# A change to a kernel

A Trainium2 kernel in raw Bass. Each change is traced through the code before it is run; then its result is given, and at the end why.

## The inputs

From the reference program:

~~~python
D_MODEL = 1024
BATCH = 1
SEQ = 256
DEPTH = 2
GRID_W = 64
CTX_LEN = 256
N_MIXERS = 4
Q_BLOCK = 128
ROPE_BASE = 10000.0
EPS = 1e-6
NEG_INF = -1e30
GQA_HEADS = 16
GQA_KV_HEADS = 4
GQA_HEAD_DIM = 64
MLA_HEADS = 16
MLA_NOPE_DIM = 64
MLA_ROPE_DIM = 32
MLA_V_DIM = 64
MLA_Q_LORA = 384
MLA_KV_LORA = 256
DIFF_HEADS = 8
DIFF_HEAD_DIM = 64
NA_HEADS = 16
NA_HEAD_DIM = 64
NA_ROWS = 8
NA_COLS = 16
NA_QROWS = Q_BLOCK // GRID_W
FFN_DIM = 2816
N_EVEN = (DEPTH + 1) // 2
N_ODD = DEPTH // 2
MIX_WIDTH = 1024
A_GROUPS = 4
A_GROUP_DIM = 128
A_WIDTH = A_GROUPS * A_GROUP_DIM
CHUNK = 128
SGU_LN_EPS = 1e-5
B_HEADS = 8
B_HEAD_DIM = 64
B_WIDTH = B_HEADS * B_HEAD_DIM
DECAY_LORA = 64
ICLR_LORA = 64
GATE_LORA = 128
B_IN = 3 * B_WIDTH + DECAY_LORA + ICLR_LORA + GATE_LORA
RWKV_GN_EPS = 64e-5
IN0 = 2 * A_WIDTH + B_IN
C_HEADS = 8
C_KV_HEADS = 2
C_GROUP = C_HEADS // C_KV_HEADS
C_HEAD_DIM = 64
C_WIDTH = C_HEADS * C_HEAD_DIM
KV_WIDTH = C_KV_HEADS * C_HEAD_DIM
N_BRANCH = 3
def setup_inputs(seed=0):
    out = dict(first_inputs(seed))
    for name, value in second_inputs(seed + 1).items():
        if name != "x":
            out[name + "_2"] = value
    return out
def setup_inputs(seed=0):
    import zlib
    import numpy as np
    out = dict(_drawn_inputs(seed))
    spreads = {}
    factors = {'norm1_g': 5.851,
     'gqa_q_norm_g': 8.0,
     'gqa_k_norm_g': 8.0,
     'mla_q_norm_g': 8.0,
     'mla_kv_norm_g': 8.0,
     'rwkv_w2_2': 4.327,
     'nsa_cmp_pos_k_2': 19.951,
     'moe_router_b_2': 3.997,
     'sgu_ln_b_2': 7.167,
     'rwkv_gn_b_2': 2.767}
    for name, (base, spread) in spreads.items():
        noise = np.random.default_rng([zlib.crc32(name.encode()), seed]).standard_normal(out[name].shape)
        drawn = base * np.exp(spread * noise) if base else spread * noise
        out[name] = jnp.asarray(drawn.astype(out[name].dtype))
    for name, factor in factors.items():
        out[name] = (out[name] * factor).astype(out[name].dtype)
    return out
~~~

## The kernel

This version passes the check below. Parts that the changes do not touch are left out, as marked.

~~~python
import math
from contextlib import ExitStack
import numpy as np
import concourse.bass as bass
from concourse import mybir
F32 = mybir.dt.float32
F32R = mybir.dt.float32r
ALU = mybir.AluOpType
ACT = mybir.ActivationFunctionType
AX = mybir.AxisListType.X
SQRT = "sqrt_and_others"
SLOT = 2048
# ... lines 13 to 16 left out
CAP = 128
CRW = 1536
EPW = 33 * 8
class Signals:
    def __init__(self, nc, ctx, known):
        self.nc, self.ctx, self.known = nc, ctx, known
        self.sems, self.n, self.events = {}, {}, {}
# ... lines 24 to 27 left out
    def did(self, name, *events):
        self.n[name] = self.n.get(name, 0) + 1
        for ev in events:
            assert ev not in self.events, ev
            self.events[ev] = (name, self.n[name])
        return self.sem(name), 1
# ... lines 34 to 39 left out
    def at(self, *ev):
        if self.known is None:
            return None, 1
        return self.known[ev]
    def last(self, name):
        return name, self.n[name]
class Lane:
    def __init__(self, e, S):
        self.e, self.S, self.past = e, S, {}
    def wait_ge(self, name, v):
        if name is not None and self.past.get(name, 0) < v:
            self.e.wait_ge(self.S.sem(name), v)
            self.past[name] = v
    def mm(self, out, lhsT, rhs, start, stop):
        return self.e.matmul(out, lhsT, rhs, start=start, stop=stop)
# ... lines 55 to 58 left out
    def transpose(self, out, in_, ident):
        return self.e.transpose(out, in_, ident)
    def act(self, out, in_, func, **kw):
        return self.e.activation(out, in_, func, **kw)
    def stt(self, out, in0, s, in1, op0, op1):
        return self.e.scalar_tensor_tensor(out=out, in0=in0, scalar=s, in1=in1, op0=op0, op1=op1)
    def tt(self, out, in0, in1, op):
        return self.e.tensor_tensor(out, in0, in1, op)
    def ts(self, out, in0, s1, s2, op0, op1=None):
        if op1 is None:
            return self.e.tensor_scalar(out, in0, s1, None, op0)
        return self.e.tensor_scalar(out, in0, s1, s2, op0, op1)
    def cp(self, out, in_):
        return self.e.tensor_copy(out, in_)
    def recip(self, out, in_):
        return self.e.reciprocal(out, in_)
    def rmax(self, out, in_, negate=None):
# ... lines 76 to 88 left out
        self.chunk, self.unit, self.at, self.cn, self.ends = chunk, unit, at, cn, False
# ... lines 90 to 138 left out
        c, at, _, fill = self.units[u]
# ... lines 140 to 172 left out
def consts():
# ... lines 174 to 179 left out
    for half in range(2):
# ... lines 181 to 191 left out
        half = rot // 2
# ... lines 193 to 232 left out
    pos = np.arange(256, dtype=np.float32)
# ... lines 234 to 257 left out
def layout():
# ... lines 259 to 274 left out
    def ffn_up(names, idx, tiles, after=None):
# ... lines 276 to 311 left out
    for half in range(2):
# ... lines 313 to 333 left out
    place = {"w2": ("rwkv_w2_2", 64, 0), "a2": ("rwkv_a2_2", 64, 64), "g2": ("rwkv_g2_2", 128, 0)}
    taken = 0
    for n, m in enumerate(RWKV_ORDER):
# ... lines 337 to 339 left out
        for which, f in low[taken:{3: 4, 4: 9, 5: 12}.get(n, taken)]:
            name, rows, at = place[which]
# ... lines 342 to 355 left out
    for j in range(4):
        for q, c0 in enumerate((1304, 1816, 2328)):
# ... lines 358 to 390 left out
def pipeline(n, stages):
    for i in range(n + len(stages) - 1):
        for lag, f in enumerate(stages):
# ... lines 394 to 400 left out
def rows3(ap, n):
    return ap.rearrange("p (a n) -> p a n", n=n)
# ... lines 403 to 421 left out
def program(nc, ctx, known):
    S = Signals(nc, ctx, known)
    did, at, landed, last = S.did, S.at, S.landed, S.last
# ... lines 425 to 429 left out
    def sb(name, cols, dt=F32):
        return ctx.enter_context(nc.sbuf_tensor(name, [128, cols], dt))
# ... lines 432 to 437 left out
    def over(name, of, col, cols, dt=F32):
        return nc.alloc_sbuf_tensor_at(name, [128, cols], dt, offset=base[of] + 4 * col)
    x = home("x", 4096)[:, :].rearrange("p (j n) -> p j n", n=512)
    h = home("h", 4096)[:, :].rearrange("p (j n) -> p j n", n=512)
    R1, R2 = home("R1", 12288), home("R2", 12288)
    CR, C0, VEC = sb("CR", CRW), sb("C0", C0W), sb("VEC", 704)
# ... lines 444 to 447 left out
    RQ = sb("RQ", 64)[:, :].rearrange("p (i n) -> p i n", n=16)
    FLAG = ctx.enter_context(nc.sbuf_tensor("FLAG", [128, 1], mybir.dt.int32))
    ring = sb("ring", RING * SLOT)
    WHI, WLO = sb("WHI", UNITS * UNIT, F32R), sb("WLO", UNITS * UNIT, F32R)
# ... lines 452 to 459 stand in the diff
    YSP = [over("YS" + n, "R2", 3584 + 2048 * i, 2048, F32R)[:, :].rearrange("p (a n) -> p a n", n=1024)
           for i, n in enumerate(("HI", "LO"))]
    DHI = over("DHI", "R2", 2048, 1024, F32R)[:, :].rearrange("p (a n) -> p a n", a=2)
    DLO = over("DLO", "R2", 3072, 1024, F32R)[:, :].rearrange("p (a n) -> p a n", a=2)
    HID = [over("HID%d" % i, "R1", 5632 * i, 5632, F32R)[:, :].rearrange("p (j n) -> p j n", n=256) for i in range(2)]
    ps = [ctx.enter_context(nc.psum_tensor("ps%d" % i, [128, 512], F32)) for i in range(8)]
    ident, ones, blk = C0[:, 0:128], C0[:, 128:256], C0[:, 256:384]
    MEANS = {1024: C0[:, 384:385], 384: C0[:, 385:386], 256: C0[:, 386:387]}
    HALF_MEAN, HALF_SUM, PARTS = C0[:, 387:389], C0[:, 389:391], C0[:, 391:395]
    SQ = R2[:, 11264:12288].rearrange("p (a n) -> p a n", a=2)
    SQP = R2[:, 11264:12288]
# ... lines 471 to 481 left out
    def take(pe, label, freed):
        i = turn_of.pop(0)
        turn_of.append(i)
        if i in freed_by:
            pe.wait_ge(*at(*freed_by[i]))
        freed_by[i] = freed
        bank_of[label] = i
        S.events["bank", label] = i
        return ps[i]
# ... lines 491 to 494 left out
    def bank(*label):
        return ps[known["bank", label] if known else 0]
    def hi_units(a, units):
        for u in units:
# ... lines 499 to 504 left out
            a.act(WHI[:, o:o + UNIT], src, ACT.Copy).then_inc(*did("w_hi", ("hi", u)))
    def lo_units(e, units):
        for u in units:
            c, col, _, _ = F.units[u]
            o = (u % UNITS) * UNIT
            e.wait_ge(*at("hi", u))
            src = ring[:, (c % RING) * SLOT + col:(c % RING) * SLOT + col + UNIT]
            e.tt(WLO[:, o:o + UNIT], src, WHI[:, o:o + UNIT], ALU.subtract).then_inc(
                *did("w_lo", ("lo", u)))
    def split_of(p, o=0):
        return WHI[:, p.at:p.at + p.cn], WLO[:, p.at:p.at + p.cn]
    def raw_of(p, rows=slice(0, 128)):
        b = (p.chunk % RING) * SLOT + p.at
        return ring[rows, b:b + p.cn]
    def closes(p, *events):
        if p.ends:
            events = events + ((("unit", p.unit) if p.unit is not None else ("raw", p.chunk)),)
        return events
    def project_group(pe, st, g, label, freed, N, X, needs):
        b = take(pe, label, freed)
        K = len(st.groups[g])
        for k, [(_, _, p)] in enumerate(st.groups[g]):
            pe.wait_ge(*at("lo", p.unit))
# ... lines 528 to 530 left out
            events = closes(p, *([label] if k == K - 1 else []))
            if events:
                m.then_inc(*did("group", *events))
# ... lines 534 to 577 left out
        nb = n["N"] // 128
# ... lines 579 to 583 left out
        nb = NORM[c]["N"] // 128
        v.wait_ge(*at("root", c))
        v.recip(RT[:, 0:nb], ROOT[:, 0:nb]).then_inc(*did("recip", ("rt", c)))
    def spread_pe(pe, c, col=0):
# ... lines 588 to 591 left out
        for i in range(n["N"] // 128):
            t = pe.mm(b[:, 128 * i:128 * i + 128], RT[:, col + i:col + i + 1].broadcast_to([128, 128]), ident, True, True)
        t.then_inc(*did("spread", ("rs", c)))
# ... lines 595 to 639 left out
    def norm_pool(g, c):
        n = NORM[c]
        for k in range(n["tiles"]):
            if by_dve(c, k):
                continue
            for s, (o, w) in enumerate(n["segs"]):
                z = slice(n["t0"] + o, n["t0"] + o + w)
                g.wait_ge(*at("nh", c, k, s))
                if n["shift"]:
                    d = n["dst"](k)[:, o:o + w]
                    g.ts(d, d, n["shift"](k, s), None, ALU.add).then_inc(*did("pool_step"))
                    g.wait_ge(*last("pool_step"))
                g.tt(HLO[:, k, z], h[:, k, z], HHI[:, k, z], ALU.subtract).then_inc(*did("h_lo_pool", ("nl", c, k, s)))
# ... lines 653 to 671 left out
    def double_pe(pe):
# ... lines 673 to 677 left out
        t.then_inc(*did("spread", ("rs_x",)))
# ... lines 679 to 684 left out
    def gains_dve(v):
# ... lines 686 to 689 left out
        v.ts(GF[:, 1:16:2], g, 1.0 / 1024, None, ALU.mult).then_inc(*did("start"))
# ... lines 691 to 720 left out
    def project_block(pe, st, groups, needs, step=None):
        bs = [take(pe, label, freed) for label, freed, _, _ in groups]
        K = len(st.groups[0])
        for k in range(K):
            for ev in needs(k):
                pe.wait_ge(*at(*ev))
            for i, (label, _, N, X) in enumerate(groups):
                [(_, _, p)] = st.groups[i][k]
                pe.wait_ge(*at("lo", p.unit))
                m = pe.mm3(bs[i][:, 0:N], split_of(p), X(k), k == 0, k == K - 1)
                events = closes(p, *([label] if k == K - 1 else []))
                if events:
                    m.then_inc(*did("group", *events))
    def normed(c):
        return lambda k: [("nl", c, k, s) for s in range(len(NORM[c]["segs"]))]
    def ada_out_dve(v, layer, m):
# ... lines 737 to 741 left out
        v.tt(o, bank("ada", layer, m)[:, 0:16].rearrange("p (j s) -> p j s", s=2), bias, ALU.add).then_inc(
            *did("mod", ("mod0", layer, m)))
        if m in (1, 4):
# ... lines 745 to 748 left out
            v.stt(go, o, 1.0, gb, ALU.add, ALU.mult).then_inc(*did("mod", ("mod", layer, m)))
# ... lines 750 to 760 left out
        for kk, p in enumerate(pieces):
# ... lines 762 to 790 left out
        for kk in range(2):
# ... lines 792 to 817 left out
        for half in range(2):
# ... lines 819 to 828 left out
    def residual_dve(v, key, j, t0, N, gates, needs=()):
# ... lines 830 to 833 left out
        if gates is None:
            v.tt(x[:, j, t0:t0 + N], b[:, 0:N], x[:, j, t0:t0 + N], ALU.add).then_inc(*did("x", ("x", key, j)))
# ... lines 836 to 843 left out
    def out_pe(pe, key, st, N, X, needs, c, before=None):
# ... lines 845 to 855 left out
    def out_dve(v, key, st, t0, N, gates, c, nxt, needs=(), norm_needs=(), after=None):
# ... lines 857 to 864 left out
    def out_act(a, st, c, nxt, after=None):
# ... lines 866 to 877 left out
    class Ffn:
# ... lines 879 to 897 left out
        def up_dve(self, v, j, half):
# ... lines 899 to 903 left out
            v.stt(u3[:, :, 1:256], p3[:, :, 0:255], V("ffn_conv_w", (self.layer, 0), c), u3[:, :, 1:256],
                  ALU.mult, ALU.add).then_inc(*did("conv_taps"))
            v.wait_ge(*last("conv_taps"))
            v.stt(u3[:, :, 0:255], p3[:, :, 1:256], V("ffn_conv_w", (self.layer, 2), c), u3[:, :, 0:255],
                  ALU.mult, ALU.add).then_inc(*did("conv_taps", ("tap", self.key, j, half)))
# ... lines 909 to 919 left out
        def part_pool(self, g, j):
            g.wait_ge(*at("hid_hi", self.key, j))
            g.tt(HID[1][:, j, :], self.u(j, 0), HID[0][:, j, :], ALU.subtract).then_inc(
# ... lines 923 to 977 left out
    def down0_pe(pe):
        st = L["down0"]
        for half in range(2):
            bs = [take(pe, ("group", "down0", 4 * half + j), ("x", "down0", 4 * half + j)) for j in range(4)]
            for k in range(22):
                pe.wait_ge(*at("d_lo", half, k))
                for j, [(_, _, p)] in enumerate(st.groups[22 * half + k]):
                    pe.wait_ge(*at("lo", p.unit))
# ... lines 986 to 995 left out
    def down0_order(st, parts, units, finish, step=None):
        for half in range(2):
# ... lines 998 to 1017 left out
    def d_low(v, half, k):
        v.wait_ge(*at("d_hi", half, k))
        v.tt(DLO[:, k % 2, :], ffn0.hid[:, k, :], DHI[:, k % 2, :], ALU.subtract).then_inc(*did("d_lo", ("d_lo", half, k)))
    def down0_act(a):
        def step(half, k):
            if half and k in (4, 7, 10, 13):
                square_act(a, 2, k // 3 - 1)
# ... lines 1025 to 1043 left out
    class Attention:
# ... lines 1045 to 1060 left out
        def max_dve(self, v, i):
# ... lines 1062 to 1066 left out
            for z in range(2):
                v.rmax(m[:, nq * z:nq * z + nq], rows3(bank("S", self.key, i, z)[:, :], 128 * nk), negate=True).then_inc(
# ... lines 1069 to 1079 left out
        def exp_act(self, a, i):
# ... lines 1081 to 1083 left out
            if i >= 2:
                a.wait_ge(*at("turned", self.key, i - 2))
# ... lines 1086 to 1092 left out
        def normalise_dve(self, v, i):
# ... lines 1094 to 1101 left out
            t.then_inc(*did("softmax", ("weights", self.key, i)))
        def turn_pe(self, pe, i):
            pr, q0, nq, nk = self.items[i]
            bs = [take(pe, ("T", self.key, i, z), ("pt", self.key, i, z)) for z in range(2)]
            pe.wait_ge(*at("weights", self.key, i))
# ... lines 1107 to 1111 left out
            t.then_inc(*did("turned", ("turned", self.key, i)))
        def copy(self, e, i, z):
            e.wait_ge(*at("turned", self.key, i))
# ... lines 1115 to 1144 left out
        def low_pool(self, g, pr):
            g.wait_ge(*at("att_hi", self.key, pr))
            g.tt(self.parts(pr)[1], self.out(pr), self.parts(pr)[0], ALU.subtract).then_inc(
# ... lines 1148 to 1168 left out
    def gqa_spread_pe(pe, m):
# ... lines 1170 to 1175 left out
        t.then_inc(*did("spread", ("gks", m)))
# ... lines 1177 to 1181 left out
    def gqa_pe(pe):
        st, steps = L["gqa_in"], L["ada0"]
        project_block(pe, st, [(("gq", m), ("gsq", m), 512, hx(0, 512)) for m in GQA_ORDER[:4]], normed(0))
        after = [[(gqa_sum_pe, 8), (gqa_sum_pe, 9), (gqa_sum_pe, 0), (gqa_sum_pe, 1), (gqa_rope_pe, 0), (gqa_rope_pe, 1)],
                 [(gqa_spread_pe, 8), (gqa_spread_pe, 9), (gqa_sum_pe, 2), (gqa_rope_pe, 2)],
                 [(gqa_rope_pe, 8), (gqa_rope_pe, 9), (gqa_sum_pe, 3), (gqa_rope_pe, 3)],
                 [(gqa_sum_pe, 4), (gqa_rope_pe, 4)], [(ada_turn_pe, 2), (gqa_sum_pe, 5), (gqa_rope_pe, 5)],
                 [(gqa_sum_pe, 6), (gqa_rope_pe, 6)]]
# ... lines 1190 to 1199 left out
        for t4 in range(4):
            b = take(pe, ("gv", t4), ("gvt", t4))
            for k, p in enumerate(pieces):
                pe.wait_ge(*at("lo", p.unit))
# ... lines 1204 to 1249 left out
    def gqa_rope_dve(v, m):
# ... lines 1251 to 1256 left out
        v.tt(d, d, t, ALU.add).then_inc(*did("qk", ("gfin", m)))
    def gqa_dve(v):
# ... lines 1259 to 1278 left out
        for t4 in range(4):
            v.wait_ge(*at("gv", t4))
            v.cp(gVT[:, t4, :], bank("gv", t4)[:, 0:256]).then_inc(*did("v_copy", ("gvt", t4)))
            if t4 == 0:
# ... lines 1283 to 1286 left out
                v.ts(RQ, RQ, 0.125, None, ALU.mult).then_inc(*did("qk", ("rq",)))
# ... lines 1288 to 1303 left out
    def attend_pe(pe, A, step=None):
# ... lines 1305 to 1314 left out
    def attend_act(a, A, step=None):
# ... lines 1316 to 1324 left out
    def attend_dve(v, A, step=None):
# ... lines 1326 to 1366 left out
    def mla_pe(pe):
# ... lines 1368 to 1387 left out
        def turned(hd):
# ... lines 1389 to 1401 left out
        for half in range(2):
# ... lines 1403 to 1457 left out
        for half in range(2):
# ... lines 1459 to 1671 left out
    def rwkv_in_dve(v):
        v.ts(OMK, VEC[:, vcols["rwkv_k_a_2", (0,)]:vcols["rwkv_k_a_2", (0,)] + 4], -1.0, 1.0, ALU.mult, ALU.add).then_inc(
            *did("kk", ("omk",)))
        def gate():
# ... lines 1676 to 1701 left out
            for g in range(4):
                v.wait_ge(*at("sg", g))
                sc = SQ[:, g % 2, 0:256]
# ... lines 1705 to 1729 left out
        def keys():
            for f in range(4):
                v.wait_ge(*at("pm", 4 + f))
                v.ts(KK[:, f, :], KP(f), V("rwkv_k_k_2", (0,), f), None, ALU.mult).then_inc(*did("kk", ("kk", f)))
            yield
            v.wait_ge(*at("kgain"))
            v.tt(PBm[:, 4:8, :], PBm[:, 4:8, :], KH, ALU.mult).then_inc(*did("kk", ("kp",)))
            v.wait_ge(*at("kroot"))
            v.ts(KRT, KRT, 1e-12, None, ALU.max).then_inc(*did("kk"))
            v.wait_ge(*last("kk"))
            v.recip(KRT, KRT).then_inc(*did("kk", ("krt",)))
            yield
            for i in range(2):
                fs = slice(2 * i, 2 * i + 2)
                v.wait_ge(*at("kks", i))
                v.tt(KK[:, fs, :], KK[:, fs, :], rows3(bank("kks", i)[:, :], 256), ALU.mult).then_inc(*did("kk", ("kk_n", i)))
            v.wait_ge(*last("kk"))
            v.tt(AA, AA, KK, ALU.mult).then_inc(*did("kk"))
        def exponents():
            v.wait_ge(*last("scan"))
            v.ts(MID, LL[:, :, :, 64], CE, None, ALU.mult)
            v.ts(NMID, LL[:, :, :, 64], -CE, None, ALU.mult).then_inc(*did("decay_mid", ("mid",)))
            v.tt(EC, LL[:, :, 0, 128], LL[:, :, 0, 64], ALU.subtract).then_inc(*did("decay_mid"))
            v.wait_ge(*last("decay_mid"))
            v.tt(EC, EC, LL[:, :, 1, 64], ALU.add).then_inc(*did("decay_mid", ("ec0",)))
            v.wait_ge(*last("kk"))
# ... lines 1756 to 1761 left out
    def rwkv_in_pool(g):
        def group(n, m):
# ... lines 1764 to 1766 left out
            g.tt(dif[n % 2], raw_t[n % 2][:, 0:256], raw_t[n % 2][:, 1:257], ALU.subtract).then_inc(*did("shift", ("dif", n)))
# ... lines 1768 to 1789 left out
    def solve_pe(pe):
        def product(c, gram, g):
            name, l, r, _, _ = gram
            lo, mid, hi = 128 * c, 128 * c + 64, 128 * c + 128
# ... lines 1794 to 1803 left out
        for c in range(2):
            lo, hi = 128 * c, 128 * c + 128
            for g in range(2):
# ... lines 1807 to 1811 left out
                t.then_inc(*did("turned", ("zt", c, g)))
# ... lines 1813 to 1935 left out
    def solve_dve(v):
# ... lines 1937 to 1941 left out
        v.wait_ge(*last("kk"))
# ... lines 1943 to 1954 left out
        def begin(c):
# ... lines 1956 to 1960 left out
            v.tt(MM, MB, row3(CR[:, 384:448], 8), ALU.mult).then_inc(*did("grams"))
# ... lines 1962 to 1964 left out
            v.tt(MZ, row3(UNIT64, 8), MM, ALU.subtract).then_inc(*did("grams", ("mz", c, 0, 0), ("mz", c, 0, 1)))
        begin(0)
        for c in range(2):
            for lv in range(1, 7):
                masked(c, *LATER[lv - 1])
                for g in range(2):
# ... lines 1971 to 1974 left out
                    v.tt(MX[:, gs, :], MX[:, gs, :], rows3(bank("lx", c, lv, g)[:, 0:256], 64), ALU.subtract).then_inc(
                        *did("levels", ("mx", c, lv, g)))
                    v.wait_ge(*at("lz", c, lv, g))
                    v.tt(MZ[:, gs, :], MZ[:, gs, :], rows3(bank("lz", c, lv, g)[:, 0:256], 64), ALU.subtract).then_inc(
# ... lines 1979 to 1986 left out
            v.cp(Y[:, :, lo_of(c):lo_of(c) + 128], rows3(bank("y", c)[:, :], 128)).then_inc(*did("grams", ("y", c)))
# ... lines 1988 to 1999 left out
    def solve_pool(g_):
# ... lines 2001 to 2008 left out
        for c in range(2):
            for lv in range(1, 6):
                for g in range(2):
# ... lines 2012 to 2015 left out
                    g_.tt(MM[:, gs, :], MB[:, gs, :], row3(CR[:, 384 + 64 * lv:448 + 64 * lv], 4), ALU.mult).then_inc(
# ... lines 2017 to 2026 left out
    def centre_dve(v, c):
        y = Y[:, :, of_chunk(c)]
        v.wait_ge(*at("om", c))
        v.stt(y, rows3(bank("om", c)[:, :], 128), -1.0 / 64, y, ALU.mult, ALU.add).then_inc(*did("outs", ("oc", c)))
# ... lines 2031 to 2045 left out
    def roots_pe(pe, c):
# ... lines 2047 to 2052 left out
        t.then_inc(*did("spread", ("ors", c)))
# ... lines 2054 to 2128 left out
    def rwkv_out_dve(v):
# ... lines 2130 to 2134 left out
        for c in range(2):
            v.wait_ge(*at("yh", 4 + c))
            v.tt(HLO[:, 4:8, of_chunk(c)], h[:, 4:8, of_chunk(c)], HHI[:, 4:8, of_chunk(c)], ALU.subtract).then_inc(
                *did("h_lo", ("yl", 4 + c)))
    def rwkv_out_pool(g):
        for k in range(4):
            g.wait_ge(*at("yh", k))
            g.tt(HLO[:, k, 0:256], h[:, k, 0:256], HHI[:, k, 0:256], ALU.subtract).then_inc(*did("h_lo_pool", ("yl", k)))
# ... lines 2143 to 2180 left out
    def glu_pool(g):
        for j in range(22):
            g.wait_ge(*at("hid_hi", "glu", j))
            g.tt(HID[1][:, j, :], sg_t[:, 2 + j % 2, :], HID[0][:, j, :], ALU.subtract).then_inc(
# ... lines 2185 to 2198 left out
    GV = GL.rearrange("p (q n) -> p q n", q=2)
# ... lines 2200 to 2205 left out
    def nsa_in_pe(pe):
# ... lines 2207 to 2211 left out
        for c in range(2):
            b = take(pe, ("nt", c), ("tok_n", c))
            for k, p in enumerate(pieces):
                pe.wait_ge(*at("lo", p.unit))
# ... lines 2216 to 2283 left out
    def nsa_in_act(a):
# ... lines 2285 to 2291 left out
        a.act(IDR, ident, ACT.Copy).then_inc(*did("masks"))
        a.act(MASKS[:, 0:128], CR[:, 640:768], ACT.Copy).then_inc(*did("masks"))
        a.act(MASKS[:, 128:256], CR[:, 640:768], ACT.Copy).then_inc(*did("masks"))
        a.act(MASKS[:, 256:286], CR[:, 1024:1054], ACT.Copy).then_inc(*did("masks"))
        a.act(MASKS[:, 288:544], CR[:, 768:1024], ACT.Copy).then_inc(*did("masks"))
        a.act(MASKS[:, 544:800], CR[:, 768:1024], ACT.Copy).then_inc(*did("masks", ("masks",)))
# ... lines 2298 to 2329 left out
    def nsa_rot_dve(v, i):
# ... lines 2331 to 2335 left out
        v.tt(dst, dst, TP[i % 2], ALU.add).then_inc(*did("qk", ("nrope", i)))
# ... lines 2337 to 2343 left out
    def compress_dve(v):
        for i in range(2):
            v.memset(ZP[i][:, :, 30:32], 0.0)
        for i, src in enumerate((KC, VC)):
# ... lines 2348 to 2353 left out
            pos = vcols[("nsa_cmp_pos_k_2", "nsa_cmp_pos_v_2")[i], (0,)]
# ... lines 2355 to 2359 left out
    def compress_out_dve(v):
        v.wait_ge(*at("z2", 0))
        v.cp(KCM, bank("z2", 0)[:, 0:30]).then_inc(*did("windows", ("cm", 0)))
        v.wait_ge(*at("z2", 1))
        v.cp(VCM[0:15, :], bank("z2", 1)[0:15, 0:128]).then_inc(*did("windows", ("cm", 1)))
    def conv_dve(v):
        v.memset(ZC[:, :, 0:2], 0.0).then_inc(*did("short_conv"))
        for j in range(4):
# ... lines 2368 to 2382 left out
            v.ts(o, ZC[:, j, 2:258], V("conv_w_2", (0, 2), j), None, ALU.mult).then_inc(*did("short_conv"))
            v.wait_ge(*last("short_conv"))
            v.stt(o, ZC[:, j, 1:257], V("conv_w_2", (0, 1), j), o, ALU.mult, ALU.add).then_inc(*did("short_conv"))
            v.wait_ge(*last("short_conv"))
            v.stt(o, ZC[:, j, 0:256], V("conv_w_2", (0, 0), j), o, ALU.mult, ALU.add).then_inc(*did("short_conv"))
            v.wait_ge(*last("short_conv"))
            v.tt(o, o, BG[:, j, :], ALU.mult).then_inc(*did("short_conv", ("cvout", j)))
    def conv_pool(g):
        for j in range(4):
            g.wait_ge(*at("oh", 4 + j))
            g.tt(HLO[:, 4 + j, 0:256], h[:, 4 + j, 0:256], HHI[:, 4 + j, 0:256], ALU.subtract).then_inc(
# ... lines 2394 to 2424 left out
    def nsa_max_dve(v, i):
# ... lines 2426 to 2437 left out
        t = v.ts(m[:, 0:4], m[:, 0:4], 0.125, None, ALU.mult)
        if tile == 0:
            for z in range(2):
                t = v.tt(zb3(nPB[0][:, 512 + 30 * z:542 + 30 * z], 15), zb3(bank("nS", i, z)[:, 256:286], 15),
                         col3(m[:, 4 + 2 * z:6 + 2 * z], 15), ALU.add)
        t.then_inc(*did("softmax", ("nmax", i)))
    def nsa_exp_act(a, i):
# ... lines 2445 to 2455 left out
        else:
            S.events["nexp", i] = S.events["nexpz", i, 1]
    def nsa_normalise_dve(v, i):
# ... lines 2459 to 2462 left out
        if tile == 0:
            v.tt(zb3(cm, 30), zb3(cm, 30), row3(CR[:, 1056:1086], 2), ALU.mult).then_inc(*did("softmax"))
# ... lines 2465 to 2467 left out
            v.ts(sm[:, 4:8], sm[:, 4:8], 1e-30, None, ALU.max).then_inc(*did("softmax"))
# ... lines 2469 to 2472 left out
        gates = GV[:, tile, 6 * pr:6 * pr + 6].rearrange("p (z c) -> p z c", c=3)[:, :, 1:3]
        t = v.tt(zb3(sm[:, 8:12], 2), zb3(sm[:, 8:12], 2), gates, ALU.mult)
        if tile == 0:
            gates = GV[:, :, 6 * pr:6 * pr + 6].rearrange("p q (z c) -> p z q c", c=3)[:, :, :, 0]
            t = v.tt(zb3(sm[:, 12:16], 2), zb3(sm[:, 12:16], 2), gates, ALU.mult)
# ... lines 2478 to 2483 left out
    def nsa_turn_pe(pe, i):
        tile, pb = i % 2, nPB[i % 2]
        pe.wait_ge(*at("nweights", i))
        for half in range(2):
            b = take(pe, ("nT", i, half), ("npt", i, half))
            for c in range(4):
                if tile == 0 and half:
                    t = pe.transpose(b[0:15, 128 * c:128 * c + 128], pb[:, 512 + 15 * c:527 + 15 * c], ident)
                else:
                    o = 512 * half + 128 * c
                    t = pe.transpose(b[:, 128 * c:128 * c + 128], pb[:, o:o + 128], ident)
            t.then_inc(*did("turned", ("nturned", i, half)))
    def nsa_copy(e, i, half):
        rows = slice(0, 15) if half and i % 2 == 0 else slice(0, 128)
# ... lines 2498 to 2501 left out
        t = e.act(d, s, ACT.Copy) if half else e.cp(d, s)
# ... lines 2503 to 2510 left out
        for half in range(2):
# ... lines 2512 to 2558 left out
    def nsa_pool(g):
        for f in range(4):
            g.wait_ge(*at("oh", f))
            g.tt(HLO[:, f, 0:256], h[:, f, 0:256], HHI[:, f, 0:256], ALU.subtract).then_inc(
                *did("h_lo_pool", ("ol", f)))
    def o_done(k):
        return [("ol", k)]
    W4 = R2[:, 9216:9600]
# ... lines 2567 to 2573 stand in the diff
    def H(k):
        return h[:, k, 256:512]
    def router_pe(pe):
        b = take(pe, ("router_t",), ("router_row",))
        for k, p in enumerate(L["router"]):
            pe.wait_ge(*at("w", p.chunk))
            pe.wait_ge(*at("nx", 10, k, 0))
            o = 32 * (k % 4)
            t = pe.mm(b[o:o + 32, 0:256], raw_of(p), H(k), k < 4, k >= 4)
# ... lines 2583 to 2589 stand in the diff
                if c + half == 0:
                    b = take(pe, ("router",), ("logits",))
                    pe.wait_ge(*at("d_cr", "moe"))
                    pe.wait_ge(*at("router_row"))
# ... lines 2594 to 2596 left out
        b = take(pe, ("place",), ("flag0",))
        pe.wait_ge(*at("two"))
        pe.wait_ge(*at("d_cr", "moe"))
        pe.mm(b[:, 0:8], before, mk[:, 0, :], True, True)
        pe.mm(b[:, 8:16], ones, mk[:, 0, :], True, False)
        pe.mm(b[:, 8:16], before, mk[:, 1, :], False, True)
        pe.mm(b[:, 16:24], ones, mk[:, 0, :], True, False)
        pe.mm(b[:, 16:24], ones, mk[:, 1, :], False, True).then_inc(*did("group", ("place",)))
    def router_act(a):
        a.wait_ge(*at("router_t"))
        a.act(LR, bank("router_t")[:, 0:256], ACT.Copy).then_inc(*did("tokens", ("router_row",)))
# ... lines 2608 to 2615 stand in the diff
        def step(op, *a, **kw):
            op(*a, **kw).then_inc(*did("route"))
            v.wait_ge(*last("route"))
        def top(src, oh, mcol):
            step(v.rmax, mcol, src)
            step(v.tt, oh, src, col3(mcol, 8), ALU.is_equal)
            step(v.tt, oh, oh, order8, ALU.mult)
            step(v.rmax, rm[:, 6:8], oh)
            step(v.tt, oh, oh, col3(rm[:, 6:8], 8), ALU.is_equal)
# ... lines 2625 to 2627 left out
        v.tt(lg, rows3(bank("router")[:, 0:16], 8), row3(RB, 2), ALU.add).then_inc(*did("route", ("logits",)))
        v.wait_ge(*last("route"))
        top(lg, oh1, rm[:, 0:2])
        step(v.stt, tmp, oh1, -1e30, lg, ALU.mult, ALU.add)
# ... lines 2632 to 2640 stand in the diff
        step(v.tt, rm[:, 2:4], rm[:, 2:4], rm[:, 4:6], ALU.mult)
# ... lines 2642 to 2656 stand in the diff
    TOGETHER = ((0, 1), (2, 3), (4, 5), (6,), (7,))
    def set_of(e):
        return e // 2 if e < 6 else e - 3
    def up_group(e, nb, w):
# ... lines 2661 to 2663 left out
    def experts(up, scatter, gather, down):
        gather(0)
        for i in range(10):
            if i < 8:
                up(i)
# ... lines 2669 to 2676 stand in the diff
        if nb:
            turn(e, nb - 1)
        elif e:
            turn(e - 1, 2)
    def nothing(*a):
# ... lines 2682 to 2707 stand in the diff
            pe.wait_ge(*at("hdn", r, e, nb))
            for i in range(n):
                t = pe.transpose(b[:, 128 * i:128 * i + 128], HDN[:, nb % 2, 128 * i:128 * i + 128], ident)
            t.then_inc(*did("turned", ("hturned", r, e, nb)))
        def product(e, g, label, freed, parts, needs):
            b = take(pe, label, freed)
            K = len(st.groups[g])
            for k, cuts in enumerate(st.groups[g]):
                for ev in needs(k):
                    pe.wait_ge(*at(*ev))
                for o, n, p in cuts:
                    pe.wait_ge(*at("lo", p.unit))
                    m = pe.mm3(b[:, o:o + n], parts(k), split_of(p), k == 0, k == K - 1)
                    ev = closes(p, *([label] if k == K - 1 and o + n == cuts[-1][0] + cuts[-1][1] else []))
                    if ev:
                        m.then_inc(*did("group", *ev))
        def up(e):
            for nb in range(3):
# ... lines 2726 to 2735 stand in the diff
            for half in range(2):
                product(e, down_group(e, half), ("mdown", r, e, half), ("ylo", r, e, half),
                        lambda k: (HDP[e % 2][0][:, k, :], HDP[e % 2][1][:, k, :]),
                        lambda k: [("hlo", r, e, k // 4)])
        def scatter(n):
            es = TOGETHER[n]
            for e in es:
                pe.wait_ge(*at("pgt", r, e))
            for q in range(4):
                b = take(pe, ("sc", r, n, q), ("sx", r, n, q))
                for e in es:
                    pe.wait_ge(*at("ylo", r, e, q // 2))
                for i in range(2):
                    k = 2 * q + i
                    for e in es:
                        for part in YSP:
                            t = pe.mm(b[:, 256 * i:256 * i + 256], part[:, e % 2, 128 * k:128 * k + 128], PPT[:, e % 4, :],
                                      e == es[0] and part is YSP[0], e == es[-1] and part is YSP[1])
                t.then_inc(*did("group", ("sc", r, n, q)))
        experts(up, scatter, gather, down)
    def experts_act(a, r):
# ... lines 2757 to 2774 stand in the diff
            if e >= 2:
                a.wait_ge(*at("mdown", r, e - 2, 1))
            a.act(HDP[e % 2][0][:, 4 * nb:4 * nb + n, :], rows3(bank("ht", r, e, nb)[:, 0:128 * n], 128),
                  ACT.Copy).then_inc(*did("hid_hi", ("hhi", r, e, nb)))
        def up(e):
            for nb, (_, wd) in enumerate(BLOCKS):
                hi_units(a, st.ahead[up_group(e, nb, 0)])
                turn_after(e, nb, turn)
                hi_units(a, st.ahead[up_group(e, nb, 1)])
                a.wait_ge(*at("mup", r, e, nb, 0))
                if nb == 2 or e:
# ... lines 2786 to 2791 stand in the diff
            for half in range(2):
                hi_units(a, st.ahead[down_group(e, half)])
                a.wait_ge(*at("mdown", r, e, half))
                if e >= 2:
                    a.wait_ge(*at("sc", r, set_of(e - 2), 3))
                a.wait_ge(*at("pgt", r, e))
                a.act(YSP[0][:, e % 2, 512 * half:512 * half + 512], bank("mdown", r, e, half)[:, :], ACT.Copy,
                      scale=GP[:, e:e + 1]).then_inc(*did("y_out", ("yhi", r, e, half)))
        experts(up, nothing, gather, down)
    def experts_dve(v, r):
# ... lines 2802 to 2818 stand in the diff
            v.wait_ge(*at("hhi", r, e, nb))
            v.tt(lo, rows3(bank("ht", r, e, nb)[:, 0:128 * n], 128), hi, ALU.subtract).then_inc(
                *did("hid_lo_dve", ("hlo", r, e, nb)))
        def up(e):
# ... lines 2823 to 2830 stand in the diff
                if nb == 2 or e:
                    v.wait_ge(*at(*(("hturned", r, e, 0) if nb == 2 else ("hturned", r, e - 1, 2 if nb == 0 else 1))))
                v.tt(HDN[:, nb % 2, 0:wd], bank("mup", r, e, nb, 1)[:, 0:wd], SGS[:, nb % 2, 0:wd], ALU.mult).then_inc(
                    *did("hidden_dve", ("hdn", r, e, nb)))
        def down(e):
            if e == 7:
                turn(7, 2)
            for half in range(2):
                lo_units(v, st.ahead[down_group(e, half)])
                z = slice(512 * half, 512 * half + 512)
                v.wait_ge(*at("yhi", r, e, half))
                v.stt(YSP[1][:, e % 2, z], bank("mdown", r, e, half)[:, :], GP[:, e:e + 1], YSP[0][:, e % 2, z],
                      ALU.mult, ALU.subtract).then_inc(*did("y_lo", ("ylo", r, e, half)))
        def scatter(n):
            for q in range(4):
                xx = x[:, 2 * q:2 * q + 2, 256:512]
                v.wait_ge(*at("sc", r, n, q))
                if n:
                    v.wait_ge(*at("sx", r, n - 1, q))
                v.tt(xx, rows3(bank("sc", r, n, q)[:, :], 256), xx, ALU.add).then_inc(*did("x", ("sx", r, n, q)))
        experts(up, scatter, gather, down)
    def fullest(lane):
        lane.wait_ge(*at("flag"))
        return lane.e.value_load(FLAG[0:1, 0:1], min_val=0, max_val=256)
    def second_pass(lane, most, done, body):
        lane.wait_ge(*at(*done))
        start, seen = dict(S.n), dict(lane.past)
        with lane.e.If(most > CAP):
            body(lane, 1)
        lane.past = seen
        raised = [(name, n - start.get(name, 0)) for name, n in S.n.items() if n > start.get(name, 0)]
        if raised:
            with lane.e.Else():
                for name, n in raised:
                    lane.e.sem_inc(S.sem(name), n)
# ... lines 2866 to 3019 left out
    def vector(v):
# ... lines 3021 to 3023 left out
        v.cp(SCP[:, :, 0:2], rows3(SC, 2)).then_inc(*did("start", ("scp",)))
# ... lines 3025 to 3105 left out
    def sync(s):
        load_chunks(s, 0, L["cut", 0])
        s.wait_ge(*at("flag"))
# ... lines 3109 to 3136 left out
    for n, at, fills in F.pieces:
# ... lines 3138 to 3170 left out
~~~

## The check

Each version is built for the chip and then run in the instruction-level simulator with its race detector on. The run must end, and the outputs must be finite and agree with the reference within bounds. A version can fail by a data race, a semaphore race, a deadlock, NaN or inf, wrong values, a read of memory that it has not written, or a refusal by the build. The simulator fills memory that was never written with NaN and refuses most reads of bytes that still belong to an earlier tile.

## Change 1, to the kernel above

~~~diff
--- before.py
+++ after.py
@@ -452,8 +452,11 @@
     HHI = over("HHI", "R2", 7168, 4096, F32R)[:, :].rearrange("p (j n) -> p j n", n=512)
     HLO = over("HLO", "h", 0, 4096, F32R)[:, :].rearrange("p (j n) -> p j n", n=512)
     HHM = over("HHM", "R2", 8192, 2048, F32R)[:, :].rearrange("p (j n) -> p j n", n=256)
-    XSP = [over("XS" + n, "R1", 2048 * i, 2048, F32R)[:, :].rearrange("p (a k n) -> p a k n", a=2, k=8)
+    XSP = [over("XS" + n, "R1", 2048 * i, 2048, F32R)[:, :].rearrange("p (k n) -> p k n", k=8)
            for i, n in enumerate(("HI", "LO"))]
+    HTP = [over("HT" + n, "R1", 4096 + 2048 * i, 2048, F32R)[:, :].rearrange("p (c n) -> p c n", c=2)
+           for i, n in enumerate(("HI", "LO"))]
+    PPR = over("PPR", "R2", 0, 512, F32R)[:, :].rearrange("p (c n) -> p c n", c=2)
     HDP = [[over("HD%s%d" % (n, j), of, col + 1408 * i, 1408, F32R)[:, :].rearrange("p (k n) -> p k n", n=128)
             for i, n in enumerate(("HI", "LO"))] for j, (of, col) in enumerate((("R1", 8192), ("h", 0)))]
     PPT = over("PPT", "R2", 512, 1024, F32R)[:, :].rearrange("p (a n) -> p a n", n=256)
@@ -2567,7 +2570,6 @@
     lg, gg, mk, pos = (rows3(W4[:, 16 * i:16 * i + 16], 8) for i in range(4))
     oh1, oh2, tmp = (rows3(W4[:, 64 + 16 * i:80 + 16 * i], 8) for i in range(3))
     rm, RB = W4[:, 112:124], W4[:, 128:136]
-    HT = R1[:, 6144:8192].rearrange("p (c n) -> p c n", c=2)
     order8 = row3(CR[:, 384:392], 2)
     before, SEL8 = CR[:, 256:384], CR[:, 392:400]
     LR = R2[:, 9600:9856]
@@ -2583,7 +2585,7 @@
         t.then_inc(*did("group", ("router_t",), *closes(p)))
         for c in range(2):
             for half in range(2):
-                b = take(pe, ("ht", c, half), ("ht", c, half))
+                b = take(pe, ("ht", c, half), ("htlo", c, half))
                 for k in range(4):
                     t = pe.transpose(b[:, 128 * k:128 * k + 128], H(4 * half + k)[:, 128 * c:128 * c + 128], ident)
                 t.then_inc(*did("turned", ("ht_t", c, half)))
@@ -2608,8 +2610,8 @@
         for c in range(2):
             for half in range(2):
                 a.wait_ge(*at("ht_t", c, half))
-                a.act(HT[:, c, 512 * half:512 * half + 512], bank("ht", c, half)[:, :], ACT.Copy).then_inc(
-                    *did("tokens", ("ht", c, half)))
+                a.act(HTP[0][:, c, 512 * half:512 * half + 512], bank("ht", c, half)[:, :], ACT.Copy).then_inc(
+                    *did("tokens", ("hthi", c, half)))
         a.wait_ge(*at("gap"))
         a.act(rm[:, 2:4], rm[:, 2:4], ACT.Exp).then_inc(*did("exp", ("gap_exp",)))
     def router_dve(v):
@@ -2632,9 +2634,24 @@
         top(tmp, oh2, rm[:, 2:4])
         v.tt(mk, oh1, oh2, ALU.add).then_inc(*did("route", ("two",)))
         v.tt(rm[:, 2:4], rm[:, 2:4], rm[:, 0:2], ALU.subtract).then_inc(*did("route", ("gap",)))
+        tokens_low(v, 0)
         v.wait_ge(*at("place"))
         step(v.cp, pos, rows3(bank("place")[:, 0:16], 8))
-        places_dve(v, 0, 0)
+        for e in range(2):
+            places_dve(v, 0, e)
+        tokens_low(v, 1)
+        step(v.rmax, rm[:, 8:9], bank("place")[:, 16:24])
+        v.cp(FLAG[:, :], rm[:, 8:9]).then_inc(*did("flag", ("flag",), ("flag0",)))
+    def tokens_low(v, c):
+        for half in range(2):
+            z = slice(512 * half, 512 * half + 512)
+            v.wait_ge(*at("hthi", c, half))
+            v.tt(HTP[1][:, c, z], bank("ht", c, half)[:, :], HTP[0][:, c, z], ALU.subtract).then_inc(
+                *did("tokens_lo", ("htlo", c, half)))
+    def gates_dve(v):
+        def step(op, *a, **kw):
+            op(*a, **kw).then_inc(*did("route"))
+            v.wait_ge(*last("route"))
         v.wait_ge(*at("gap_exp"))
         step(v.ts, rm[:, 4:6], rm[:, 2:4], 1.0, None, ALU.add)
         step(v.recip, rm[:, 4:6], rm[:, 4:6])
@@ -2642,15 +2659,15 @@
         step(v.tt, oh1, oh1, col3(rm[:, 4:6], 8), ALU.mult)
         step(v.tt, oh2, oh2, col3(rm[:, 2:4], 8), ALU.mult)
         v.tt(gg, oh1, oh2, ALU.add).then_inc(*did("route", ("weights",)))
-        step(v.rmax, rm[:, 8:9], bank("place")[:, 16:24])
-        v.cp(FLAG[:, :], rm[:, 8:9]).then_inc(*did("flag", ("flag",), ("flag0",)))
-    PP = R2[:, 0:512].rearrange("p (a c n) -> p a c n", a=2, c=2)
+    PP = R2[:, 0:512].rearrange("p (c n) -> p c n", c=2)
     GP = R2[:, 7680:7688]
+    def of_pair(e):
+        return slice(128 * (e % 2), 128 * (e % 2) + 128)
     def places_dve(v, r, e):
         if e >= 2:
-            v.wait_ge(*at("gathered", r, e - 2))
+            v.wait_ge(*at("placed", r, e // 2 - 1))
         for c in range(2):
-            t = v.ts(PP[:, e % 2, c, :], CR[:, CAP * r:CAP * r + 128], pos[:, c, e:e + 1], mk[:, c, e:e + 1],
+            t = v.ts(PPR[:, c, of_pair(e)], CR[:, CAP * r:CAP * r + 128], pos[:, c, e:e + 1], mk[:, c, e:e + 1],
                      ALU.is_equal, ALU.mult)
         t.then_inc(*did("places", ("places", r, e)))
     SGS, HDN = rows3(R2[:, 1536:2560], 512), rows3(R2[:, 2560:3584], 512)
@@ -2669,8 +2686,8 @@
             for n, es in enumerate(TOGETHER):
                 if es[-1] == i - 2:
                     scatter(n)
-            if i + 1 < 8:
-                gather(i + 1)
+            if i in (1, 3, 5):
+                gather((i + 1) // 2)
             if 0 <= i - 1 < 8:
                 down(i - 1)
     def turn_after(e, nb, turn):
@@ -2682,26 +2699,28 @@
         pass
     def experts_pe(pe, r):
         st = L["moe", r]
-        def gather(e):
-            i = e % 2
-            pe.wait_ge(*at("places", r, e))
-            for c in range(2):
-                for half in range(2):
-                    pe.wait_ge(*at("ht", c, half))
-            for half in range(2):
-                b = take(pe, ("gx", r, e, half), ("xlo", r, e, half))
-                for k in range(4 * half, 4 * half + 4):
-                    for c in range(2):
-                        t = pe.mm(b[:, 128 * (k % 4):128 * (k % 4) + 128], HT[:, c, 128 * k:128 * k + 128],
-                                  PP[:, i, c, :], c == 0, c == 1)
-                t.then_inc(*did("group", ("gx", r, e, half)))
-            b = take(pe, ("pgt", r, e), ("pgt", r, e))
+        def gather(p):
+            for e in (2 * p, 2 * p + 1):
+                pe.wait_ge(*at("places", r, e))
+            for i, name in enumerate(("hi", "lo")):
+                for kk in range(4):
+                    b = take(pe, ("gx" + name, r, p, kk), ("x" + name, r, p, kk))
+                    for k in (2 * kk, 2 * kk + 1):
+                        for c in range(2):
+                            pe.wait_ge(*at("ht" + name, c, k // 4))
+                            t = pe.mm(b[:, 256 * (k % 2):256 * (k % 2) + 256], HTP[i][:, c, 128 * k:128 * k + 128],
+                                      PPR[:, c, :], c == 0, c == 1)
+                    t.then_inc(*did("group", ("gx" + name, r, p, kk)))
+        def spread(p):
             pe.wait_ge(*at("weights"))
-            for c in range(2):
-                pe.transpose(b[:, 128 * c:128 * c + 128], PP[:, i, c, :], ident)
-            for c in range(2):
-                t = pe.mm(b[:, 256:257], PP[:, i, c, :], gg[:, c, e:e + 1], c == 0, c == 1)
-            t.then_inc(*did("turned", ("gathered", r, e)))
+            for e in (2 * p, 2 * p + 1):
+                b = take(pe, ("pgt", r, e), ("pgt", r, e))
+                for c in range(2):
+                    pe.transpose(b[:, 128 * c:128 * c + 128], PP[:, c, of_pair(e)], ident)
+                for c in range(2):
+                    t = pe.mm(b[:, 256:257], PP[:, c, of_pair(e)], gg[:, c, e:e + 1], c == 0, c == 1)
+                t.then_inc(*did("turned", ("gathered", r, e)))
+            S.events["placed", r, p] = S.events["gathered", r, 2 * p + 1]
         def turn(e, nb):
             n = BLOCKS[nb][1] // 128
             b = take(pe, ("ht", r, e, nb), ("hlo", r, e, nb))
@@ -2726,10 +2745,12 @@
                 for w in range(2):
                     product(e, up_group(e, nb, w), ("mup", r, e, nb, w),
                             ("silu_m", r, e, nb) if w == 0 else ("hdn", r, e, nb),
-                            lambda k: (XSP[0][:, e % 2, k, :], XSP[1][:, e % 2, k, :]),
-                            lambda k: [("xlo", r, e, k // 4)])
+                            lambda k: (XSP[0][:, k, of_pair(e)], XSP[1][:, k, of_pair(e)]),
+                            lambda k: [("xhi", r, e // 2, k // 2), ("xlo", r, e // 2, k // 2)])
                     if w == 0:
                         turn_after(e, nb, turn)
+                    elif nb == 0 and e % 2 == 0:
+                        spread(e // 2)
         def down(e):
             if e == 7:
                 turn(7, 2)
@@ -2757,18 +2778,20 @@
         st = L["moe", r]
         if r:
             hi_units(a, st.first)
-        def gather(e):
-            for half in range(2):
-                a.wait_ge(*at("gx", r, e, half))
-                if e >= 2:
-                    a.wait_ge(*at("mup", r, e - 2, 2, 1))
-                a.act(XSP[0][:, e % 2, 4 * half:4 * half + 4, :], rows3(bank("gx", r, e, half)[:, :], 128),
-                      ACT.Copy).then_inc(*did("x_hi", ("xhi", r, e, half)))
-            a.wait_ge(*at("gathered", r, e))
-            if e >= 4:
-                a.wait_ge(*at("sc", r, set_of(e - 4), 3))
-            a.act(PPT[:, e % 4, :], bank("pgt", r, e)[:, 0:256], ACT.Copy)
-            a.act(GP[:, e:e + 1], bank("pgt", r, e)[:, 256:257], ACT.Copy).then_inc(*did("gates", ("pgt", r, e)))
+        def gather(p):
+            if p:
+                a.wait_ge(*at("mup", r, 2 * p - 1, 2, 1))
+            for kk in range(4):
+                a.wait_ge(*at("gxhi", r, p, kk))
+                a.act(XSP[0][:, 2 * kk:2 * kk + 2, :], rows3(bank("gxhi", r, p, kk)[:, :], 256), ACT.Copy).then_inc(
+                    *did("x_hi", ("xhi", r, p, kk)))
+        def spread(p):
+            for e in (2 * p, 2 * p + 1):
+                a.wait_ge(*at("gathered", r, e))
+                if e >= 4:
+                    a.wait_ge(*at("sc", r, set_of(e - 4), 3))
+                a.act(PPT[:, e % 4, :], bank("pgt", r, e)[:, 0:256], ACT.Copy)
+                a.act(GP[:, e:e + 1], bank("pgt", r, e)[:, 256:257], ACT.Copy).then_inc(*did("gates", ("pgt", r, e)))
         def turn(e, nb):
             n = BLOCKS[nb][1] // 128
             a.wait_ge(*at("hturned", r, e, nb))
@@ -2786,6 +2809,8 @@
                     a.wait_ge(*at(*(("hdn", r, e, 0) if nb == 2 else ("hdn", r, e - 1, 2 if nb == 0 else 1))))
                 a.act(SGS[:, nb % 2, 0:wd], bank("mup", r, e, nb, 0)[:, 0:wd], ACT.Silu).then_inc(
                     *did("silu", ("silu_m", r, e, nb)))
+                if nb == 0 and e % 2 == 0:
+                    spread(e // 2)
         def down(e):
             if e == 7:
                 turn(7, 2)
@@ -2802,17 +2827,18 @@
         st = L["moe", r]
         if r:
             lo_units(v, st.first)
-        def places(e):
-            if (r, e) != (0, 0):
-                places_dve(v, r, e)
-        def gather(e):
-            i = e % 2
-            if e == 0:
-                places(0)
-            for half in range(2):
-                v.wait_ge(*at("xhi", r, e, half))
-                v.tt(XSP[1][:, i, 4 * half:4 * half + 4, :], rows3(bank("gx", r, e, half)[:, :], 128),
-                     XSP[0][:, i, 4 * half:4 * half + 4, :], ALU.subtract).then_inc(*did("x_lo", ("xlo", r, e, half)))
+        def gather(p):
+            if p:
+                v.wait_ge(*at("mup", r, 2 * p - 1, 2, 1))
+            elif r:
+                for e in range(2):
+                    places_dve(v, r, e)
+            for kk in range(4):
+                v.wait_ge(*at("gxlo", r, p, kk))
+                v.cp(XSP[1][:, 2 * kk:2 * kk + 2, :], rows3(bank("gxlo", r, p, kk)[:, :], 256)).then_inc(
+                    *did("x_lo", ("xlo", r, p, kk)))
+            if (r, p) == (0, 0):
+                gates_dve(v)
         def turn(e, nb):
             n = BLOCKS[nb][1] // 128
             hi, lo = (z[:, 4 * nb:4 * nb + n, :] for z in HDP[e % 2])
@@ -2823,8 +2849,8 @@
             for nb, (_, wd) in enumerate(BLOCKS):
                 lo_units(v, st.ahead[up_group(e, nb, 0)])
                 turn_after(e, nb, turn)
-                if nb == 1 and e < 7:
-                    places(e + 1)
+                if nb < 2 and e in (1, 3, 5):
+                    places_dve(v, r, e + 1 + nb)
                 lo_units(v, st.ahead[up_group(e, nb, 1)])
                 v.wait_ge(*at("silu_m", r, e, nb))
                 v.wait_ge(*at("mup", r, e, nb, 1))
~~~

### Trace

1. The hunks, in order.
- Buffers: `XSP` becomes (k=8, n=256) over R1 0:4096. `HTP` hi/lo takes R1 4096:6144 and 6144:8192. `PPR` is an F32R alias of R2 0:512.
- The F32 `HT` at R1 6144:8192 is removed.
- `router_pe`: the four `ht` banks are now freed by `htlo`.
- `router_act`: copies into `HTP[0]`, raising `hthi` on `tokens`.
- `router_dve`: adds `tokens_low`, both places and an earlier flag. The gate arithmetic moves to `gates_dve`.
- `PP`/`places_dve`: pair layout, with a wait on `placed`.
- `experts`: gathers only at i = 1, 3, 5, after the initial one.
- `experts_pe`: pair `gather` with eight banks, and a separate `spread` with two.
- `up` on PE: new `XSP` indices, `spread` after group (0,1) of even experts.
- ACT: pair `gather`, and `spread` after the nb 0 silu. DVE: pair `gather`, `gates_dve`, and places at e in (1,3,5), nb 0 and 1.

2. Extents. Each `XSP` and `HTP` part is 2048 columns, as 8·256 or 2·1024. `HTP` ends at R1 8192 and `HDP[0]` starts there, ending at 8192+2816=11008. `PPR` is 2·256=512, ending where `PPT` begins. These are aliases inside existing homes, so SBUF use does not grow.

3. Are earlier readers of R1 4096:6144 finished when ACT writes `HTP[0]`? `HID[0]` covers 0:5632 and `HID[1]` 5632:11264. The first write follows `a.wait_ge(*at("ht_t", c, half))`, a PE increment issued after the router matmuls. The PSUM page states that matmuls start and complete in program order, so every earlier PE reader on that queue is covered. The engine bodies that place `router_pe` after the glu down projection are left out. The old `HT` already lay over `HID[1]` under the same event. No printed line puts a live tile in the added range.

4. Is the token split correct and ordered? ACT writes `HTP[0]` as F32R and raises `hthi`. DVE waits `at("hthi", c, half)`, reads one PSUM input and `HTP[0]`, and writes `HTP[1]`. The bank is freed by `("htlo", c, half)`, so PE cannot reuse it between the two readers. ACT and DVE do not read that bank together. PE waits on `"ht" + name, c, k // 4` for each product: k=0 needs half 0, k=7 half 1.

5. Is the gather product right? For k=5, kk=2, output columns 256:512 receive the two c terms; each start is c==0. The Trainium skill's PSUM page says a start clears the written bits of the whole bank. The k=4 sum at 0:256 is complete by then, and its data stays. Selection by a 0/1 `PPR` of already rounded hi and lo parts returns those parts, so copying lo into `XSP[1]` equals the former subtraction. Free size 256 fits the bank: 2·256=512 fp32. `PPR` is written with an F32R output, and `PP` reads the same 0/1 bit patterns as F32 for the transposes.

6. Same-engine reads on DVE. `places_dve` reads `pos` and `mk`. `step(v.cp, pos, ...)` waits on the last `route`, whose count includes the increment of `mk` and of the gap. `rmax` into `rm[:, 8:9]` is a `step`, so the `FLAG` copy is ordered. `gates_dve` waits on `gap_exp` before reading `rm[:, 2:4]`. The flag column is disjoint from columns 2:8.

7. Router banks. PE takes router_t, ht00, router, ht01, ht10, ht11, place. Can the later `htlo` release block `place`? `htlo` follows `two` on DVE, and `two` depends only on the logits, whose bank is taken earlier. If the bank of router_t, ht00, router or ht01 were reused that soon, its release would still need nothing from `place`; the banks of ht10 and ht11 are the last two taken before it, so the rotation reaches them last. `tokens_low(v, 0)` waits only on ACT copies, which precede ACT's wait on `gap`; `gap` itself is raised before `tokens_low`. No cycle.

8. First gather. PE `gather(0)` needs places 0 and 1, both issued in `router_dve`. Its eight takes reach at most the router's banks, released by `router_row`, `htlo`, `logits` and `flag0`, all produced without the gather. ACT drains hi, DVE drains lo. `gates_dve` comes after the DVE gather, but PE first waits on `weights` in `spread(0)`, after up(0) nb 0. DVE reaches `gates_dve` with only `gxlo` and `gap_exp` as waits, and `gap_exp` is in `router_act`, ahead of the ACT gather. Closed.

9. `spread(0)` order. ACT splits units for groups (0,0,0) and (0,0,1), does silu, then waits `gathered`. PE finishes both products before spread. DVE supplies their lo units without waiting on pgt. The order is consistent, and `down(0)`, the first user of `GP` and `yhi`, is at i=1.

10. Middle trip, i=1. DVE in up(1) writes expert 2 at nb 0 and expert 3 at nb 1 (`e + 1 + nb`), each after `placed 0`, which is `gathered(r,1)`. That PE instruction comes after both the gather and transposes of pair 0, so `PPR` is free. PE `gather(1)` follows up(1). ACT and DVE both wait `mup(r,1,2,1)` before overwriting `XSP`, covering both experts' readers. With an eight-bank rotation, the last gather take meets the bank of mup(1,2,1), released by `hdn` inside DVE up(1), before its gather.

11. i=3 and i=5. At i=3, scatter(0) precedes gather(2) on all three lanes that use them. Four gather takes may wait on `sx(0,q)`, which DVE performs before waiting on `gxlo`. In up(4), ACT overwrites `PPT` slots 0 and 1 after `sc` of set 0, issued at i=3. For experts 6 and 7, `set_of(2)` and `set_of(3)` are 1, and scatter(1) is at i=5, before up(6). Places 6 and 7 come at e=5 after `placed 2`; gather(3) is last. Neither expert range nor slot runs over.

12. Consumption. For e=5, k=7, PE waits `xhi(r,2,3)` and `xlo(r,2,3)` and reads columns 128:256, the odd expert's half. PE `spread(p)` reads `of_pair(e)` alike. In up(2), pgt2 takes a bank last holding a lo gather piece, which DVE released in gather(1).

13. Second pass. `elif r` writes places 0 and 1 with no wait of its own. `second_pass` first waits on `done`, whose event lies in left-out lines; the former places(0) had that protection too. DVE's write to `XSP[1]` waits on `gxlo(1,0,kk)`, behind all pass 0 PE work. `CR[:, 128:256]` is the offset index table. The skipped branch adds every raised semaphore through `raised`, including the changed counts. `placed` is only an alias of an event and adds no increment.

14. Weighing. No printed access lacks an order, and no wait closes a cycle. The riskiest new access is the overwrite of the shared pair buffer `XSP` during the pipeline, closed by `wait_ge(*at("mup", r, 2 * p - 1, 2, 1))` on ACT and DVE. The remaining doubt is earlier data in R1 4096:6144 and R2 256:512, which unseen lines could hold. The forecast is a pass.

Verdict before the run: it passes the check (chance of passing: 83 in 100).

### Result

The version read memory that it had not written, or went out of bounds.

~~~text
RuntimeError: Attempt to read data for sbuf tensor R2 (id: 9) accessed memory that's potentially conflicting with
  - PPR_56 (line 439, 
~~~

## Trying a fix

The message, cut after "line 439,", says that a read of `R2` met bytes belonging to `PPR_56`; 439 is the allocation line inside `over`, not the line of the read. The change makes `PPR` an F32R tensor on R2 columns 0:512 and lets `places_dve` write only it. `PP` is a view of `R2` on the same columns. After `places`, `spread` multiplies `PP[:, c, of_pair(e)]` with `gg`: the bytes were last written as `PPR`, so the read by the other name is refused. The line that sets it off is the store into `PPR`. A repair must give each operand type its own written tensor. `HDP[1]` ends at h column 2816, so 2816:3328 can hold `PPR`, after `place` has followed the router's reads of `H`. `XSP`, `HTP`, `PPT`, `HDP` and `YSP` show no such mixed use.

~~~diff
--- before.py
+++ after.py
@@ -457,5 +457,5 @@
     HTP = [over("HT" + n, "R1", 4096 + 2048 * i, 2048, F32R)[:, :].rearrange("p (c n) -> p c n", c=2)
            for i, n in enumerate(("HI", "LO"))]
-    PPR = over("PPR", "R2", 0, 512, F32R)[:, :].rearrange("p (c n) -> p c n", c=2)
+    PPR = over("PPR", "h", 2816, 512, F32R)[:, :].rearrange("p (c n) -> p c n", c=2)
     HDP = [[over("HD%s%d" % (n, j), of, col + 1408 * i, 1408, F32R)[:, :].rearrange("p (k n) -> p k n", n=128)
             for i, n in enumerate(("HI", "LO"))] for j, (of, col) in enumerate((("R1", 8192), ("h", 0)))]
@@ -2668,6 +2668,7 @@
             v.wait_ge(*at("placed", r, e // 2 - 1))
         for c in range(2):
-            t = v.ts(PPR[:, c, of_pair(e)], CR[:, CAP * r:CAP * r + 128], pos[:, c, e:e + 1], mk[:, c, e:e + 1],
-                     ALU.is_equal, ALU.mult)
+            for dst in (PP, PPR):
+                t = v.ts(dst[:, c, of_pair(e)], CR[:, CAP * r:CAP * r + 128], pos[:, c, e:e + 1], mk[:, c, e:e + 1],
+                         ALU.is_equal, ALU.mult)
         t.then_inc(*did("places", ("places", r, e)))
     SGS, HDN = rows3(R2[:, 1536:2560], 512), rows3(R2[:, 2560:3584], 512)
~~~

`spread` now reads `R2` bytes written as `R2`, and `gather` reads `PPR` bytes written as `PPR`. The last of four stores raises `places`, so no count changes; `placed` guards both buffers. The new risk is a left-out reader of h columns 2816:3328, though `HDP[1]` already destroys the rest of h in this stage. A later fault, hidden because the run stopped at this read, weighs more: pair order, banks or values. A pass is likely. Chance of passing: 80 in 100.

The patched version passed the check.

The run confirms that reading each buffer under the name it was written by removes the refusal, and that h columns 2816:3328 can serve; the patched version was not run on a chip. The patch meets the simulator's ownership rule. It keeps the same selection values in two places, so for a chip, where the shared bytes would likely have served, it only quiets the check. It gives up one shared buffer: 512 more columns and four stores per expert, not two. "must give each operand type its own written tensor" is too strong: the ownership rule asks only that the reads it checks, most but not all, go through the tensor by which the bytes were written, and it says nothing of operand types. "already destroys the rest of h" is false: columns 3328:4096 stay.

## Why change 1 failed

The simulator keeps the owner of bytes by tensor, and allocation at an equal address does not make two tensors one. The rule comes from the message and the check's text, not from a skill page. Before the change both the DVE stores and the PE reads went through `R2`, which protected them.

A chip would likely be unharmed (not run). The address is the same, `places` orders write before read, and the values are 0 or 1, stored in a float32-sized format. Only the checker objects.

The trace in hindsight. Step 5 went wrong: "`PP` reads the same 0/1 bit patterns as F32 for the transposes". It saw the two names and treated equal bits as enough. It never asked under which tensor the bytes were written, although the check names a refusal of that kind. The patched version keeps both names but stores the selection once under each.

Step 1 called `PPR` an alias, and step 2 checked only its extent.

Step 14 doubted R2 256:512 as newly used. The old `PP`, with a=2, c=2 and n=128, already filled all 512 columns. It also named the `XSP` overwrite as the riskiest access and left the remaining doubt to unseen lines.

Step 10's bank count rests on an eight-entry `turn_of`, whose list is not printed. On that same rotation, step 8's "at most the router's banks" is one short: the router takes seven banks, so one of the eight gather takes meets a bank last taken before the router, whose release the step never checked. That gap has no bearing on the failure. Step 11's "on all three lanes that use them" is also wrong for `scatter`: `experts_act` passes `nothing` in its place, so only PE and DVE run both. This has no bearing on the failure either.

To carry over. When a change moves a write to a tensor allocated over another, list every reader of those bytes and check that each reads through the new tensor and not through a slice of the old one. Equal address, equal bits and a semaphore between them do not satisfy this simulator.
